# A change to a kernel

A Trainium2 kernel in Tile for eight cores. Each change is traced through the code before it is run; then its result is given, and at the end why.

## The inputs

From the reference program:

~~~python
D_MODEL = 1024
BATCH = 1
SEQ = 256
DEPTH = 2
CTX_LEN = 256
GRID_W = 64
N_MOD = 9
EPS = 1e-6
D_FF = 256 * (-(-(8 * D_MODEL // 3) // 256))
SSD_HEAD_DIM = 64
SSD_HEADS = D_MODEL // SSD_HEAD_DIM
SSD_INNER = SSD_HEADS * SSD_HEAD_DIM
SSD_GROUPS = 2
SSD_STATE = 128
SSD_CONV = 5
SSD_CHUNK = 128
CONV_DIM = SSD_INNER + 2 * SSD_GROUPS * SSD_STATE
POOL_WINDOWS = (2, 4, 8, 16)
N_POOL = len(POOL_WINDOWS)
POOL_WIDTH = D_MODEL
POOL_GROUP = POOL_WIDTH // N_POOL
MIX_A_WIDTH = SSD_INNER + POOL_WIDTH
IN_A = SSD_INNER + CONV_DIM + 2 * SSD_HEADS + POOL_WIDTH
NA_HEAD_DIM = 64
NA_HEADS = D_MODEL // NA_HEAD_DIM
NA_WIDTH = NA_HEADS * NA_HEAD_DIM
WIN_ROWS = 8
WIN_COLS = 16
COL_BLOCK = 16
COL_BAND = COL_BLOCK + WIN_COLS
N_EVEN = (DEPTH + 1) // 2
N_ODD = DEPTH // 2
kernel_name = 'hybrid_ssd_pool_natten_macaron_dit'
_drawn_inputs = setup_float32
def setup_float32(seed: int = 0) -> dict:
    key = jax.random.key(0)
    ks = jax.random.split(key, 26)
    f32 = jnp.float32
    D = D_MODEL
    def nrm(k, shape, scale):
        return jax.random.normal(k, shape, f32) * scale
    dt0 = jnp.exp(jax.random.uniform(ks[14], (N_EVEN, 2, SSD_HEADS), f32, math.log(1e-3), math.log(1e-1)))
    return {
        'x': nrm(ks[0], (BATCH, SEQ, D), 1.0),
        'c': nrm(ks[1], (BATCH, D), 1.0),
        'ctx': nrm(ks[2], (BATCH, CTX_LEN, D), 1.0),
        'c_ctx': nrm(ks[3], (D,), 1.0),
        'ada_w': nrm(ks[4], (DEPTH, D, N_MOD * D), D ** -0.5),
        'ada_b': nrm(ks[5], (DEPTH, N_MOD * D), 0.02),
        'norm_g': 1.0 + nrm(ks[6], (DEPTH, 3, D), 0.1),
        'ffn_w1': nrm(ks[7], (DEPTH, 2, D, D_FF), D ** -0.5),
        'ffn_w3': nrm(ks[8], (DEPTH, 2, D, D_FF), D ** -0.5),
        'ffn_w2': nrm(ks[9], (DEPTH, 2, D_FF, D), D_FF ** -0.5),
        'ssd_in_w': nrm(ks[10], (N_EVEN, D, IN_A), D ** -0.5),
        'ssd_conv_w': nrm(ks[11], (N_EVEN, SSD_CONV, CONV_DIM), SSD_CONV ** -0.5),
        'ssd_conv_b': nrm(ks[12], (N_EVEN, CONV_DIM), 0.02),
        'ssd_dt_bias': dt0 + jnp.log(-jnp.expm1(-dt0)),
        'ssd_a_log': jnp.log(jax.random.uniform(ks[13], (N_EVEN, 2, SSD_HEADS), f32, 1.0, 16.0)),
        'ssd_d': 1.0 + nrm(ks[15], (N_EVEN, SSD_HEADS), 0.1),
        'ssd_norm_g': 1.0 + nrm(ks[16], (N_EVEN, SSD_INNER), 0.1),
        'pool_w': nrm(ks[17], (N_EVEN, N_POOL, POOL_GROUP, POOL_GROUP), POOL_GROUP ** -0.5),
        'pool_scale': 1.0 + nrm(ks[18], (N_EVEN, POOL_WIDTH), 0.1),
        'mix_a_out_w': nrm(ks[19], (N_EVEN, MIX_A_WIDTH, D), MIX_A_WIDTH ** -0.5),
        'na_qkv_w': nrm(ks[20], (N_ODD, D, 3 * NA_WIDTH), D ** -0.5),
        'na_rpb': nrm(ks[21], (N_ODD, NA_HEADS, 2 * WIN_ROWS - 1, 2 * WIN_COLS - 1), 0.2),
        'na_out_w': nrm(ks[22], (N_ODD, NA_WIDTH, D), NA_WIDTH ** -0.5),
        'final_norm_g': 1.0 + nrm(ks[23], (D,), 0.1),
    }
def setup_float32(seed=0):
    import zlib
    import numpy as np
    out = dict(_drawn_inputs(seed))
    spreads = {}
    factors = {'ssd_conv_b': 7.458, 'ssd_d': 8.0, 'na_rpb': 5.56}
    for name, (base, spread) in spreads.items():
        noise = np.random.default_rng([zlib.crc32(name.encode()), seed]).standard_normal(out[name].shape)
        drawn = base * np.exp(spread * noise) if base else spread * noise
        out[name] = __import__('jax').numpy.asarray(drawn.astype(out[name].dtype))
    for name, factor in factors.items():
        out[name] = (out[name] * factor).astype(out[name].dtype)
    return out
def setup_inputs():
    return {k: jnp.asarray(v).astype(jnp.bfloat16) for k, v in setup_float32(0).items()}
~~~

## The kernel

This version passes the check below. Parts that the changes do not touch are left out, as marked.

~~~python
import numpy as np
import ml_dtypes
import concourse.bass as bass
from concourse import mybir
BF = mybir.dt.bfloat16
F32 = mybir.dt.float32
I32 = mybir.dt.int32
OP = mybir.AluOpType
AF = mybir.ActivationFunctionType
AX = mybir.AxisListType
W8 = ("core_a", "core_b", "hbm")
EPS = 1e-6
def input_shard_spec():
    return {
        "x": (None, None, W8),
        "ctx": (None, None, W8),
        "c": (None, W8),
        "c_ctx": (W8,),
        "ada_w": (None, W8, None),
        "norm_g": (None, None, W8),
        "ffn_w1": (None, None, None, W8),
        "ffn_w3": (None, None, None, W8),
# ... lines 23 to 28 left out
def _consts():
    i = np.arange(128)
    s, l = i[:, None], i[None, :]
    NEG = -30000.0
# ... lines 33 to 48 left out
def _pool_mats():
    t = np.arange(256)
    out = np.zeros((4, 256, 256), np.float32)
    for g, w in enumerate((2, 4, 8, 16)):
        lo = np.clip(t - w // 2, 0, 255)
        hi = np.clip(t + w - 1 - w // 2, 0, 255)
        tt = t[:, None]
        out[g] = ((tt >= lo[None]) & (tt <= hi[None])) / (hi - lo + 1)[None].astype(np.float32)
        out[g] -= np.eye(256)
    return out.reshape(1024, 256).astype(ml_dtypes.bfloat16)
def kernel(tc, ins, outs):
    from contextlib import ExitStack
    with ExitStack() as es:
        _body(tc, ins, outs, es)
class _Model:
    XL = 150.0
    def __init__(self):
        self.eng = dict.fromkeys(("PE", "ACT", "DVE", "POOL"), 0.0)
        self.fin = {}
        self.by = {}
        self.use = {}
        self.dma = 0.0
        self.tick = {}
        self.table = None
        self.read = {}
    def pe_cost(self, t, cols, rows, floor):
        k = int((t + 8650.0) // 3413.333)
        def warm(j):
            return self.tick.get(j - 1, 0) >= 3060
        c = cols * (0.833 if not warm(k) else 0.513 if warm(k - 1) else 0.427)
        self.tick[k] = self.tick.get(k, 0) + cols * rows / 128.0
        return max(c, floor)
    def when(self, name, e):
        t = self.fin.get(name, 0.0)
        return t + (0.0 if e == "PE" and self.by.get(name) == "PE" else self.XL)
    def record(self, e, op, out, srcs, extra):
        n = 1
# ... lines 86 to 96 left out
        if e == "PE":
            cols = n
            if any("float32" in str(x.dtype) for x in srcs):
                cols *= 4
            t = max(t, self.read.get(out.name, -self.XL) + self.XL)
            c = self.pe_cost(t, cols, srcs[0].shape[0], 27.0 if out.shape[0] == 128 else 80.0)
        elif e == "ACT":
            c = (50 if psum else 93) + 0.836 * n
            f = {"Exp": "e", "Tanh": "e", "Silu": "s", "Softplus": "l"}.get(str(extra).split(".")[-1])
            if f and f != self.table and not (f == "e" and str(extra).endswith("Tanh") and self.table == "s"):
                self.table = f
                c += 1283
        elif e == "DVE":
            half = not psum and all("float32" not in str(x.dtype) for x in list(srcs) + [out])
            c = 64 + n * (0.6 if half and op != "scalar_tensor_tensor" else 1.04)
            if psum and op == "scalar_tensor_tensor":
                c += 60
        else:
# ... lines 115 to 118 left out
        self.by[out.name] = e
        for x in srcs:
            self.use[x.name] = max(self.use.get(x.name, 0.0), t)
            if e != "PE":
                self.read[x.name] = max(self.read.get(x.name, 0.0), t)
    def exchange(self, dst, src, ns):
        t = max(self.eng["POOL"], self.fin.get(src.name, 0.0)) + 500.0
        t = max(t, self.dma) + ns
        self.dma = t
        self.fin[dst.name] = t + 250.0
        self.by[dst.name] = "DMA"
class _Eng:
    def __init__(self, real, e, model):
        self.__dict__.update(real=real, e=e, model=model)
    def __getattr__(self, op):
        f = getattr(self.real, op)
        if op == "dma_start" or not callable(f):
            return f
        def call(*a, **kw):
            r = f(*a, **kw)
            out = kw.get("out", a[0] if a else None)
            vals = list(a[1:] if "out" not in kw else a) + [v for k, v in kw.items() if k != "out"]
            srcs = [x for x in vals if hasattr(x, "name") and hasattr(x, "space")]
            extra = a[2] if op == "activation" and len(a) > 2 else None
            self.model.record(self.e, op, out, srcs, extra)
            import sys
            print("MD", r.ins.name, self.e, self.model.eng[self.e], out.name, file=sys.stderr)
            return r
        return call
class _Sched:
    def __init__(self, model):
        self.m = model
        self.tasks = []
        self.ev = set()
        self.idle = None
    def add(self, gen, prio, *deps):
        self.tasks.append([gen, prio, deps])
    def post(self, name):
        self.ev.add(name)
    def ready(self, deps):
        t = 0.0
        for d in deps:
            if isinstance(d, str):
                if d not in self.ev:
                    return None
            elif isinstance(d, int):
# ... lines 165 to 173 left out
    def run(self):
        while self.tasks:
            now = self.m.eng["PE"]
            best = None
            for k in self.tasks:
                r = self.ready(k[2])
                if r is not None:
                    key = (max(r, now + 40.0), k[1])
                    if best is None or key < best[0]:
                        best = (key, k)
            assert best is not None, "all tasks blocked"
            k = best[1]
            if self.idle is not None and best[0][0] - now > 400.0:
                self.idle(best[0][0] - 250.0)
            try:
                y = next(k[0])
            except StopIteration:
                self.tasks.remove(k)
                continue
            k[1], k[2] = y[0], y[1:]
def _body(tc, ins, outs, es):
    nc = tc.nc
    mdl = _Model()
    V, A, T, G = [
        _Eng(x, e, mdl) for x, e in ((nc.vector, "DVE"), (nc.scalar, "ACT"), (nc.tensor, "PE"), (nc.gpsimd, "POOL"))
    ]
    S = nc.sync
    wp = es.enter_context(tc.tile_pool(name="wp", bufs=1))
    ap = es.enter_context(tc.tile_pool(name="ap", bufs=1))
    adp = es.enter_context(tc.tile_pool(name="adp", bufs=3))
    pmm = es.enter_context(tc.tile_pool(name="pmm", bufs=1, space=bass.MemoryType.PSUM))
    psm = es.enter_context(tc.tile_pool(name="psm", bufs=2, space=bass.MemoryType.PSUM))
    pyy = es.enter_context(tc.tile_pool(name="pyy", bufs=1, space=bass.MemoryType.PSUM))
    sch = _Sched(mdl)
    NMM = 5
    ring = {}
    spare = set()
    def slot(t, tag, n):
        r = ring.setdefault(tag, [])
        r.append(t.name)
        if len(r) > n:
            mdl.fin["slot" + t.name] = mdl.use.get(r[-1 - n], 0.0) + 150.0
        return t
    def W(shape, dt, name):
        return wp.tile(shape, dt, name=name, tag=name)
    def B(shape, dt, tag, bufs=1):
        return slot(ap.tile(shape, dt, name=tag, tag=tag, bufs=bufs), tag, bufs)
    banks = [None] * NMM
    def free_banks():
        return [
            (0.0 if n is None else mdl.use.get(n, 0.0), k)
            for k, n in enumerate(banks)
            if n is None or n in spare or n in mdl.read
        ]
    sch.banks = free_banks
    def PM(dt=F32):
        f = free_banks()
        assert f, "no bank to write to"
        u, k = min(f)
        t = pmm.tile([128, 512 if dt == F32 else 1024], dt, name="mm", tag=f"mm{k}")
        if banks[k] is not None:
            mdl.fin["slot" + t.name] = u + 150.0
        banks[k] = t.name
        return t
    def PS(dt=F32):
        return slot(psm.tile([128, 512 if dt == F32 else 1024], dt, name="sm", tag="sm"), "sm", 2)
    cdram = nc.inline_tensor(_consts(), name="k_consts")
    pdram = nc.inline_tensor(_pool_mats(), name="k_pool")
    xin = {"l": W([128, 2, 128], BF, "xin_l"), "c": W([128, 2, 128], BF, "xin_c")}
    cst = W([128, 8 * 128 + 64], BF, "cst")
    cid = W([128, 256], BF, "cid")
    crow = W([2, 128], BF, "crow")
    vec = W([128, 128], BF, "vec")
    vecb = W([128, 128], BF, "vecb")
    hv = W([128, 10], BF, "hv")
    w13 = {}
    w13f = {}
    w2 = {}
    for i in range(2):
        for j in range(2):
            if (i, j) != (1, 1):
# ... lines 255 to 257 left out
                w13[i, j] = t[:, 0:5632].rearrange("p (u k f) -> p u k f", u=2, k=8)
                w2[i, j] = W([128, 3, 1024], BF, f"w2_{i}{j}")
    w13[1, 1] = w13[0, 0]
    w13f[1, 1] = w13f[0, 0]
    w2[1, 1] = w2[0, 0]
    inw = W([128, 8, 644], BF, "inw")
    plm = W([128, 2, 256], BF, "plm")
    plw = W([128, 256], BF, "plw")
    outw = W([128, 3, 1024], BF, "outw")
    qkv = inw[:, :, 0:384]
    now = outw[:, 0, :]
    pT = outw[:, 1:3, :].rearrange("p h (k q) -> p h k q", k=4)
    tt = W([14, 127], BF, "tt")
    nab = W([128, 2, 2, 4, 64], BF, "nab")
# ... lines 272 to 281 left out
    for t_, ns in ((crow, 2500.0), (xin["c"], 2800.0), (cid, 3300.0), (xin["l"], 3200.0), (vec, 6500.0)):
        mdl.fin[t_.name] = ns
    hist = []
    depth = [3]
# ... lines 286 to 289 left out
    def wload(out, in_, ns):
        i = S.dma_start(out=out, in_=in_)
        if len(hist) >= depth[0]:
            tc.add_manual_dep(
                i.ins,
                hist[-depth[0]].ins.name,
                mybir.DependencyInfo(mybir.DependencyClass.Sync, mybir.DependencyReason.DATA),
                reason="pace",
            )
        for g in gate_on:
            tc.add_manual_dep(
                i.ins,
                g.ins.name,
                mybir.DependencyInfo(mybir.DependencyClass.Sync, mybir.DependencyReason.DATA),
                reason="order",
            )
        gate_on.clear()
        hist.append(i)
        t = max(dma_t[0], mdl.eng["PE"])
        if len(lf) >= depth[0]:
            t = max(t, lf[-depth[0]] + 800.0)
        dma_t[0] = t + ns * 1.15
        lf.append(dma_t[0] + 1100.0)
        mdl.fin[out.name] = lf[-1]
        if smalls:
            o, x = smalls.pop(0)
            S.dma_start(out=o, in_=x)
        return lf[-1]
    def load_ada(i, j):
        t = adp.tile([128, 3072], BF, name="ada", tag="ada")
        for h in range(2):
            e = wload(
                t[:, h * 1536 : h * 1536 + 1536],
                ins["ada_w"][i, :, j * 1024 + h * 1536 : j * 1024 + h * 1536 + 1536],
                1180,
            )
        return t, e
# ... lines 327 to 335 left out
    )
    def load_ffn(i, j, after=()):
        for h in range(2):
            for n, nm in enumerate(("ffn_w1", "ffn_w3")):
                src = ins[nm][i, j].rearrange("(k p) f -> p k f", p=128)
                if after and after[2 * h + n] is not None:
                    gate_on.append(after[2 * h + n])
                wload(w13[i, j][:, n, 4 * h : 4 * h + 4, :], src[:, 4 * h : 4 * h + 4, :], 1090)
        src = ins["ffn_w2"][i, j]
        if after:
            return
        load_w2(i, j)
    def load_w2(i, j, after=None):
        src = ins["ffn_w2"][i, j]
        if after is not None:
            gate_on.append(after)
        for k in range(2):
            wload(w2[i, j][:, k, :], src[k * 128 : k * 128 + 128, :], 760)
        wload(w2[i, j][0:96, 2, :], src[256:352, :], 570)
    est = {}
    def early_loads(after):
        dma_t[0] = 7300.0
        load_ffn(0, 0, after)
    def early_loads2():
        dma_t[0] = 14500.0
# ... lines 361 to 383 left out
        iw = ins["ssd_in_w"][0].rearrange("(k p) f -> p k f", p=128)
        wload(inw[:, :, 128:256], iw[:, :, bass.ds(pid * 128 + 1024, 128)], 1456)
        wload(inw[:, :, 256:384], iw[:, :, bass.ds(g4 * 128 + 2048, 128)], 1456)
        wload(inw[:, :, 384:512], iw[:, :, bass.ds(g4 * 128 + 2304, 128)], 1456)
        wload(inw[:, :, 640:642], iw[:, :, bass.ds(pid * 2 + 2560, 2)], 448)
        wload(inw[:, :, 642:644], iw[:, :, bass.ds(pid * 2 + 2576, 2)], 448)
        est["prep"] = dma_t[0] + 2000
        wload(inw[:, :, 0:128], iw[:, :, bass.ds(pid * 128, 128)], 1456)
        wload(inw[:, :, 512:640], iw[:, :, bass.ds(pid * 128 + 2592, 128)], 1456)
        wload(plm[:], pdram[bass.ds(g2 * 256, 256), :].rearrange("(c p) l -> p c l", p=128), 364)
        wload(plw[:], ins["pool_w"][0].rearrange("g c d -> (g c) d")[bass.ds(pid * 128, 128), :], 200)
        wload(outw[:, 0:1, :], ins["mix_a_out_w"][0][bass.ds(pid * 128, 128), :].unsqueeze(1), 760)
        for k in range(2):
            wload(
                outw[:, 1 + k : 2 + k, :],
                ins["mix_a_out_w"][0][bass.ds(g2 * 256 + (1024 + k * 128), 128), :].unsqueeze(1),
                760,
            )
        load_ffn(0, 1)
        for o, x in smalls:
            S.dma_start(out=o, in_=x)
        smalls.clear()
    ada1 = []
    def late_loads():
        depth[0] = 1
        for j in (0, 3, 6):
            ada1.append(load_ada(1, j))
        load_ffn(1, 0)
        scr = nc.dram_tensor("na_scr", [14, 64 * 127], BF)
        S.dma_start(
            out=scr[:, :].rearrange("a (q u) -> a q u", u=127),
            in_=tt[:].unsqueeze(1).to_broadcast([14, 64, 127]),
        )
        for qr in range(4):
            for h in range(2):
                e0 = 7 * h + 3 - qr
                src = scr[e0 : e0 + 4, 63 : 63 + 64 * 126].rearrange("e (q u) -> q e u", u=126)[:, :, 0:64]
                S.dma_start(out=nab[64 * (qr % 2) : 64 * (qr % 2) + 64, h, qr // 2, :, :], in_=src)
        load_ffn(1, 1)
    def na_loads():
        qw = ins["na_qkv_w"][0].rearrange("(k p) f -> p k f", p=128)
        for j in (1, 2, 0):
            wload(qkv[:, :, j * 128 : (j + 1) * 128], qw[:, :, bass.ds(pid * 128 + j * 1024, 128)], 1456)
        wload(now, ins["na_out_w"][0], 760)
    def cc(n):
        return cst[:, n * 128 : (n + 1) * 128]
    U, L, GT, LT, MF, MB = [cc(n) for n in range(1, 7)]
    ID, ONE = cid[:, 0:128], cid[:, 128:256]
    TRI = (U, L)
    MASK = (MF, MB)
    DEC = (GT, LT)
    xdtp = {s: W([128, 2, 2, 256], BF, f"xdtp_{s}") for s in "cl"}
    hpd = {(s, c): W([128, 2, 256], BF, f"hpd_{s}{c}") for s in "cl" for c in range(2)}
    xpad = {(s, m): W([128, 260], BF, f"xpad_{s}{m}") for s in "cl" for m in range(3)}
    vpad = W([128, 4, 2, 128], BF, "vpad")
    qpad = W([128, 2, 256], BF, "qpad")
    hb = {s: W([128, 8, 256], BF, f"hb_{s}") for s in "cl"}
    rb = {s: W([128, 8, 256], BF, f"rb_{s}") for s in "cl"}
    ssb = [W([128, 8, 2], F32, f"ssb{n}") for n in range(13)]
    mdb = [W([128, 8, n], F32, f"mdb{k}") for k, n in enumerate((6, 12, 18))]
    fin = [W([128, 8, 128], BF, f"fin{t}") for t in range(2)]
    ssh = [W([128, 8, 1], F32, f"ssh{t}") for t in range(2)]
    ssb0 = W([128, 8, 4], F32, "ssb_0")
    shf = [W([128, 8, 4], BF, "shf0"), W([128, 8, 6], BF, "shf1")]
    shared = [hb[s][:] for s in "cl"] + [rb[s][:] for s in "cl"] + [t[:] for t in ssb] + [t[:] for t in mdb] + [t[:] for t in fin] + [t[:] for t in ssh] + [ssb0[:], shf[0][:], shf[1][:]]
    cc_ = es.enter_context(
        tc.collective(replica_groups=[list(range(8))], shared_outs=shared, sems=52)
    )
    sems = list(cc_.sems)
    import sys
    def LOG(*a):
        print("LOG", *a, file=sys.stderr)
    def gather(dst, src):
        mdl.exchange(dst, src, 1470.0 * dst.free_size() / 2048 if dst.free_size() >= 1024 else 40.0)
        LOG("ag" if dst.shape[-1] == 256 else "ag_small", mdl.fin[dst.name])
        sem = sems.pop(0)
        n = cc_.remote_dma_broadcast_einops(dst, src, remote_sem=sem, repeat="R p f -> S p R f")
        cc_.wait_inc(sem, n, acquire=[dst])
    def a2a(dst, src):
        mdl.exchange(dst, src, 1470.0 * dst.free_size() / 2048 if dst.free_size() >= 1024 else 140.0)
        LOG("a2a" if dst.shape[-1] == 256 else "a2a_small", mdl.fin[dst.name])
        sem = sems.pop(0)
        n = cc_.remote_dma_broadcast_einops(dst, src, remote_sem=sem, rearrange="R p S f -> S p R f")
        cc_.wait_inc(sem, n, acquire=[dst])
# ... lines 468 to 470 left out
    identf = W([128, 128], F32, "identf")
    p = PS(BF)
    T.transpose(p[:, 0:2], crow[:], ID[0:2, 0:2])
    A.activation(s2[:], p[:, 0:2], AF.Silu)
    V.tensor_copy(out=identf[:], in_=ID)
# ... lines 476 to 496 left out
    def mod_part(i, at, j0, nj, k, ns, prio):
        ps = PS()
        src = W([128, 8, nj, 2], F32, f"mds{k}")
        for t in range(nj * 8):
            col = (t % 24) * 128
            T.matmul(ps[:, 2 * t : 2 * t + 2], lhsT=at[t // 24][:, col : col + 128], rhs=s2[:], start=True, stop=True)
            if t % 24 == 23 and t + 1 < nj * 8:
                yield prio, at[(t + 1) // 24]
        modsrc[0] = V.tensor_copy(out=src[:], in_=ps[:, 0 : 16 * nj].rearrange("p (j q s) -> p q j s", j=nj, q=8))
        a2a(mdb[k][:], src[:].rearrange("p q j s -> p q (j s)"))
        yield 0.0, mdb[k]
        red = W([128, nj * 2], F32, f"mdr{k}")
        V.tensor_reduce(out=red[:], in_=mdb[k][:].rearrange("p r f -> p f r"), axis=AX.X, op=OP.add)
        V.tensor_tensor(
            out=mods[i][:, j0 : j0 + nj, :],
            in0=red[:].rearrange("p (j s) -> p j s", s=2),
            in1=vT[:, 9 * i + j0 : 9 * i + j0 + nj].unsqueeze(2).to_broadcast([128, nj, 2]),
            op=OP.add,
        )
        if k:
            js = (3, 6) if i == 0 else (0, 3, 6)
            sh = W([128, 2 * len(js)], BF, f"shs{i}")
            for q, j in enumerate(js):
                V.tensor_copy(out=sh[:, 2 * q : 2 * q + 2], in_=mods[i][:, j, :])
            gather(shf[i][:], sh[:])
        for n in ns:
            mod_finish(i, n)
        sch.post(f"mod{i}{ns[0]}")
    X = {}
    def load_x(s):
        p = PS(BF)
        for c in range(2):
            T.transpose(p[:, c * 128 : c * 128 + 128], xin[s][:, c, :], ID)
        X[s] = B([128, 256], F32, f"X{s}", bufs=2)
        V.tensor_copy(out=X[s][:], in_=p[:, 0:256])
    SI = {"l": 0, "c": 1}
# ... lines 533 to 549 left out
    def rstd_bcast(s, src, prio, *need):
        sq = B([128, 256], BF, "sq" + s)
        square(sq[:], src)
        yield 0.0, sq
        p = PS()
        for c in range(2):
            T.matmul(p[:, c : c + 1], lhsT=sq[:, c * 128 : c * 128 + 128], rhs=ONE[:, 0:1], start=True, stop=True)
        ss = B([128, 2], F32, "ss" + s)
        V.tensor_scalar(out=ss[:], in0=p[:, 0:2], scalar1=128 * EPS, scalar2=None, op0=OP.add)
# ... lines 559 to 563 left out
        V.tensor_reduce(out=tot[:], in_=dst[:].rearrange("p r f -> p f r"), axis=AX.X, op=OP.add)
        y = newton(tot[:], s)
        yield (0.0, y) + need
        p2 = PS()
        for c in range(2):
            T.matmul(
# ... lines 570 to 576 left out
    def first_stats():
        ps = PS()
        for q, s in enumerate("cl"):
            sq = B([128, 256], BF, "sq" + s)
# ... lines 581 to 593 left out
    def first_rstd():
        tot = W([128, 4], F32, "tot0")
        V.tensor_reduce(out=tot[:], in_=ssb0[:].rearrange("p r f -> p f r"), axis=AX.X, op=OP.add)
        y = newton(tot[:], "z", n=4)
        for q, s in enumerate("cl"):
            p2 = PS()
            for c in range(2):
                T.matmul(
# ... lines 602 to 608 left out
    def norm_gather(s, i, n, prio, first=False):
# ... lines 610 to 625 left out
    def stats(s, sq, ev):
        p = PS()
        for c in range(2):
            T.matmul(p[:, c : c + 1], lhsT=sq[:, c * 128 : c * 128 + 128], rhs=ONE[:, 0:1], start=True, stop=True)
        yield from stats_tail(s, p, ev)
    def stats_tail(s, p, ev):
        ss = B([128, 2], F32, "ss" + s)
        V.tensor_scalar(out=ss[:], in0=p[:, 0:2], scalar1=128 * EPS, scalar2=None, op0=OP.add)
# ... lines 634 to 638 left out
        V.tensor_reduce(out=tot[:], in_=dst[:].rearrange("p r f -> p f r"), axis=AX.X, op=OP.add)
# ... lines 640 to 655 left out
    def scale_gather(s, i, n, prio, warmf=None, need=None):
        k = SI[s]
        def send():
            h = B([128, 256], BF, "hloc" + s)
            V.tensor_scalar(out=h[:], in0=X[s][:], scalar1=gs[:, 3 * i + n, k : k + 1], scalar2=None, op0=OP.mult)
            gather(hb[s][:], h[:])
# ... lines 662 to 672 left out
    bT = {}
    def ffn_bias(i, j, prio):
        p = PS()
        c0 = 2 if i == 0 else 4 * j
        for m, M in enumerate((128, 128, 96)):
            for u in range(2):
                q = 2 * (2 * m + u)
                for k in range(8):
                    o = (u * 8 + k) * 352 + m * 128
                    T.matmul(
                        p[:, q : q + 2],
                        lhsT=w13f[i, j][:, o : o + 128],
                        rhs=shf[i][:, k, c0 : c0 + 2],
                        start=(k == 0),
                        stop=(k == 7),
                    )
                yield (prio,)
        b = W([128, 6, 2], F32, f"bT{i}{j}")
        V.tensor_copy(out=b[:, 0:4, :].rearrange("p a s -> p (a s)"), in_=p[:, 0:8])
        V.tensor_copy(out=b[0:96, 4:6, :].rearrange("p a s -> p (a s)"), in_=p[0:96, 8:12])
        bT[i, j] = b
        sch.post(f"b{i}{j}")
    def evac(out, in_):
        n = out.free_size()
        t = mdl.when(in_.name, "ACT")
        a = max(mdl.eng["ACT"], t) + 50 + 0.836 * n
        v = max(mdl.eng["DVE"], t) + 64 + 1.04 * n
        if a <= v:
            A.copy(out, in_)
        else:
            V.tensor_copy(out=out, in_=in_)
    def square(out, src):
        t = mdl.when(src.name, "ACT")
        if max(mdl.eng["ACT"], t) + 307.0 <= max(mdl.eng["DVE"], t) + 335.0:
            A.activation(out, src, AF.Square)
        else:
            V.tensor_tensor(out=out, in0=src, in1=src, op=OP.mult)
# ... lines 710 to 727 left out
    def ffn(s, i, j, prio, warmf=None, halves=False):
# ... lines 729 to 734 left out
        def first(m, M, p):
            sg = B([128, 256], BF, "sg", bufs=2)
            if not late:
                A.activation(sg[0:M, :], p[0:M, 0:256], AF.Silu)
                return sg
            t1 = B([128, 256], F32, "t1", bufs=2)
            V.tensor_tensor(out=t1[0:M, :], in0=p[0:M, 0:256], in1=rsb[s][0:M, :], op=OP.mult)
            A.activation(sg[0:M, :], t1[0:M, :], AF.Silu, bias=bT[i, j][0:M, 2 * m, k_ : k_ + 1])
            return sg
# ... lines 744 to 758 left out
        def known():
            ev = (f"b{i}{j}", f"r{s}{i}{n}")
            return sch.ready(ev) is not None and mdl.when(rsb[s].name, "DVE") < mdl.eng["PE"] + 300.0
# ... lines 762 to 797 left out
        def w2mm(o, dt, m):
            M = (128, 128, 96)[m]
            T.matmul(
                o,
                lhsT=w2[i, j][0:M, m, dt * 128 : dt * 128 + 128],
                rhs=hid[m][0:M, :],
                start=(m == 0),
                stop=(m == 2),
            )
# ... lines 807 to 830 left out
    def prep():
        p = PS(BF)
        T.transpose(p[:, 0:20], vecb[0:20, :], ID[0:20, 0:20])
        V.tensor_copy(out=vB[:], in_=p[:, 0:20])
        t0 = mdl.eng["PE"]
        for j in range(15):
            if j % 2:
                V.tensor_scalar(out=diag[:, j, :], in0=ID, scalar1=vB[:, j : j + 1], scalar2=None, op0=OP.mult)
            else:
                A.activation(diag[:, j, :], ID, AF.Copy, scale=vB[:, j : j + 1])
            yield 0.5, t0 + 400.0 * (j + 1)
        V.tensor_scalar(out=dcol[0:64, :], in0=hv[0:64, 8:9], scalar1=0.5, scalar2=None, op0=OP.mult)
        V.tensor_scalar(out=dcol[64:128, :], in0=hv[64:128, 9:10], scalar1=0.5, scalar2=None, op0=OP.mult)
        V.tensor_scalar(out=diagD[:], in0=ID, scalar1=dcol[:], scalar2=None, op0=OP.mult)
# ... lines 845 to 858 left out
        V.tensor_copy(out=mixb[:].rearrange("p u s -> p (u s)"), in_=p[:, 0:8])
        V.tensor_scalar(out=zb05[:], in0=mixb[:, 0, :], scalar1=0.5, scalar2=None, op0=OP.mult)
# ... lines 861 to 875 left out
    H = {}
    def head_view(ap3):
        return ap3.rearrange("p d (a b) -> p d a b", b=64)[:, :, 0:4:3, :]
# ... lines 879 to 886 left out
        V.scalar_tensor_tensor(out=num[:], in0=num[:], scalar=2.0, in1=ey[:], op0=OP.mult, op1=OP.mult)
        V.tensor_tensor(out=y1[:], in0=num[:], in1=y1[:], op=OP.add)
        V.scalar_tensor_tensor(out=dt[:], in0=raw[:], scalar=0.0, in1=y1[:], op0=OP.max, op1=OP.add)
        ndA = B([128, 2, 4], BF, "ndA" + s)
        V.tensor_tensor(out=ndA[:], in0=dt[:], in1=acoef[:].unsqueeze(1).to_broadcast([128, 2, 4]), op=OP.mult)
        dA = B([128, 2, 4], BF, "dA" + s)
        V.tensor_scalar(out=dA[:], in0=ndA[:], scalar1=-1.0, scalar2=None, op0=OP.mult)
        V.tensor_scalar(out=dt[:], in0=dt[:], scalar1=0.5, scalar2=None, op0=OP.mult)
# ... lines 895 to 903 left out
        V.scalar_tensor_tensor(out=wdt[:], in0=dec[:, :, 0:4], scalar=0.5, in1=dt[:], op0=OP.mult, op1=OP.mult)
# ... lines 905 to 952 left out
        V.tensor_tensor(out=tz[:], in0=pz[:, 0:256], in1=r[:], op=OP.mult)
# ... lines 954 to 959 left out
        V.scalar_tensor_tensor(out=zs[:], in0=zt[:], scalar=1.0, in1=zv[:], op0=OP.add, op1=OP.mult)
# ... lines 961 to 998 left out
    def mixer(s, prio):
# ... lines 1000 to 1046 left out
                def small(tag):
                    return B([128, 2, 4], F32, tag + s)
# ... lines 1049 to 1114 left out
        pst = pyy.tile([128, 512], F32, name="st", tag="st")
# ... lines 1116 to 1123 left out
        def S_(c, d):
            return pst[:, 256 * c + 128 * d : 256 * c + 128 * d + 128].rearrange("p (h e) -> p h e", h=2)
        def advance(prev, c, d, name):
            t = B([128, 2, 64], F32, "hadv", bufs=2)
            V.tensor_tensor(
                out=t[:],
                in0=prev,
                in1=dec[:, c, 4 + 2 * d : 6 + 2 * d].unsqueeze(2).to_broadcast([128, 2, 64]),
                op=OP.mult,
            )
            o = W([128, 2, 64], F32, name)
            V.tensor_tensor(out=o[:], in0=t[:], in1=S_(c, d), op=OP.add)
            return o
        def put(c, d, src):
            V.tensor_scalar(out=head_view(hpd[s, c][:])[:, d], in0=src, scalar1=0.5, scalar2=None, op0=OP.mult)
# ... lines 1139 to 1176 left out
        py = pyy.tile([128, 512], F32, name="py", tag="st")
# ... lines 1178 to 1195 left out
        V.scalar_tensor_tensor(out=yz[:], in0=py[:, 0:256], scalar=0.5, in1=zs[:], op0=OP.mult, op1=OP.mult)
# ... lines 1197 to 1201 left out
        V.scalar_tensor_tensor(out=yn[:], in0=yz[:], scalar=vT[:, 25:26], in1=r[:, 0:256], op0=OP.mult, op1=OP.mult)
# ... lines 1203 to 1205 left out
        def omm(p, q, e, m):
            T.matmul(
                p[:, e * 256 : e * 256 + 256],
                lhsT=outw[:, wk[m], q * 128 : q * 128 + 128],
                rhs=rhs[m],
                start=(m == 0),
                stop=(m == 2),
            )
# ... lines 1214 to 1232 left out
    vb = {s: W([128, 128], F32, f"vb_{s}") for s in "cl"}
    def nabias():
        V.tensor_tensor(
            out=nab[:].rearrange("p h t r c -> p (h t r) c"),
            in0=nab[:].rearrange("p h t r c -> p (h t r) c"),
            in1=cst[:, 1024:1088].unsqueeze(1).to_broadcast([128, 16, 64]),
            op=OP.add,
        )
    def kv_bias(prio):
        p = PS()
        for u in range(2):
            for k in range(8):
                T.matmul(
                    p[:, 2 * u : 2 * u + 2],
                    lhsT=qkv[:, k, u * 128 : u * 128 + 128],
                    rhs=shf[1][:, k, 2:4],
                    start=(k == 0),
                    stop=(k == 7),
                )
        V.tensor_copy(out=bqk[:].rearrange("p u s -> p (u s)"), in_=p[:, 0:4])
        yield (prio,)
        p = PS()
        for q, s in enumerate("lc"):
            for k in range(8):
                T.matmul(
                    p[:, q * 128 : q * 128 + 128],
                    lhsT=shf[1][:, k, 2 + q : 3 + q].to_broadcast([128, 128]),
                    rhs=qkv[:, k, 256:384],
                    start=(k == 0),
                    stop=(k == 7),
                )
            V.tensor_copy(out=vb[s][:], in_=p[:, q * 128 : q * 128 + 128])
        nabias()
        sch.post("bkv")
    def kv(s, prio):
# ... lines 1268 to 1292 left out
        V.tensor_tensor(out=tk[:], in0=pk[:, 0:256], in1=r[:], op=OP.mult)
# ... lines 1294 to 1309 left out
        for c in range(2):
            for hh in range(2):
                V.scalar_tensor_tensor(
                    out=vpad[:, k0 + c, hh, hh * 64 : hh * 64 + 64],
                    in0=pv[:, c * 128 + hh * 64 : c * 128 + hh * 64 + 64],
                    scalar=rtok[s][:, c : c + 1],
                    in1=vb[s][:, hh * 64 : hh * 64 + 64],
                    op0=OP.mult,
                    op1=OP.add,
                )
        yield (prio,) + ((qpad, kT[s]) if s == "l" else ())
    HG = "lc"
# ... lines 1322 to 1328 left out
    def down_half(i, j, t, hid, prio):
        y = B([128, 8, 128], BF, "ysrc" + HG[t])
        for d in range(0, 8, 4):
            p = PM()
            for e in range(4):
                for m, M in enumerate((128, 128, 96)):
                    T.matmul(
                        p[:, e * 128 : e * 128 + 128],
                        lhsT=w2[i, j][0:M, m, (d + e) * 128 : (d + e) * 128 + 128],
                        rhs=hid[m][0:M, :],
                        start=(m == 0),
# ... lines 1340 to 1345 left out
        a2a(rbh[t], y[:])
        sch.post(f"y{t}{i}{j}")
    def residual_half(t, i, n):
        r = rbh[t]
        yield 0.0, r
        p = PS()
        for q in range(8):
            T.matmul(p[:, 0:128], lhsT=ID, rhs=r[:, q, :], start=(q == 0), stop=(q == 7))
# ... lines 1354 to 1363 left out
    def newton1(tot, s):
        y = B([128, 1], F32, "ny0" + s)
        V.tensor_scalar(
            out=y[:].bitcast(I32), in0=tot.bitcast(I32), scalar1=-0.5, scalar2=1597463007.0, op0=OP.mult, op1=OP.add
        )
        for it, c in enumerate((-3.0, -12.0)):
            u = B([128, 1], F32, f"na{it}" + s)
            V.scalar_tensor_tensor(out=u[:], in0=y[:], scalar=tot, in1=y[:], op0=OP.mult, op1=OP.mult)
            z = B([128, 1], F32, f"ny{it + 1}" + s)
            V.scalar_tensor_tensor(out=z[:], in0=u[:], scalar=c, in1=y[:], op0=OP.add, op1=OP.mult)
            y = z
        return y
    def sumsq_half(t):
        sq = B([128, 128], BF, "sq" + HG[t])
        square(sq[:], Xh[t])
        return sq
    def send_sum(t, sq):
        p = PS()
        T.matmul(p[:, 0:1], lhsT=sq[:], rhs=ONE[:, 0:1], start=True, stop=True)
        ss = B([128, 1], F32, "ss" + HG[t])
        A.activation(ss[:], p[:, 0:1], AF.Copy, scale=256.0, bias=256 * 128 * EPS)
        dst = ssh.pop(0)
        gather(dst[:], ss[:])
        return dst
    def rstd_half(t, dst):
        tot = B([128, 1], F32, "tot" + HG[t])
        V.tensor_reduce(out=tot[:], in_=dst[:].rearrange("p r f -> p f r"), axis=AX.X, op=OP.add)
        return newton1(tot[:], HG[t])
    sqh = {}
    sent = []
    def stats_both(n):
        p = PS()
        for t in range(2):
            T.matmul(p[:, t : t + 1], lhsT=sqh[t][:], rhs=ONE[:, 0:1], start=True, stop=True)
        yield from stats_tail("l", p, f"r{n}")
    def send_half(t, n, warmf=None):
        h = B([128, 128], BF, "hloc" + HG[t])
        V.tensor_scalar(out=h[:], in0=Xh[t], scalar1=gs[:, 3 + n, 0:1], scalar2=None, op0=OP.mult)
        gather(hbh[t], h[:])
        if warmf is not None:
            A.activation(warm[:], warm[:], warmf)
        sqh[t] = sumsq_half(t)
        sent.append(n)
        if sent.count(n) == 2:
            sch.add(stats_both(n), 0.0, sqh[0], sqh[1])
    def scale_up(t, pp, hid):
# ... lines 1410 to 1418 left out
        def part(m):
            M = Ms[m]
            c0 = 256 * (m % 2)
            ts[m] = B([128, 2, 128], F32, ("t3", "t1", "t3")[m], bufs=2)
            V.tensor_tensor(
                out=ts[m][0:M],
                in0=pp[m // 2][0:M, c0 : c0 + 256].rearrange("p (u q) -> p u q", u=2),
                in1=r[0:M, tok].unsqueeze(1).to_broadcast([M, 2, 128]),
                op=OP.mult,
            )
            sg[m] = B([128, 128], BF, "sg", bufs=2)
            A.activation(sg[m][0:M, :], ts[m][0:M, 0, :], AF.Silu, bias=b[0:M, 2 * m, 0:1])
        def join(m):
            M = Ms[m]
            hd = B([128, 128], BF, f"hid{m}" + g)
            V.scalar_tensor_tensor(
                out=hd[0:M, :],
                in0=ts[m][0:M, 1, :],
                scalar=b[0:M, 2 * m + 1, 0:1],
                in1=sg[m][0:M, :],
                op0=OP.add,
                op1=OP.mult,
            )
            hid.append(hd)
        part(0)
        part(1)
        join(0)
        yield 0.0, f"u{t}2"
        yield 0.0, pp[1]
        part(2)
        join(1)
        join(2)
        sch.post(f"h{t}")
    def tail(t, prio):
        g = HG[t]
        tok = slice(t * 128, t * 128 + 128)
        yield prio, f"y{t}10"
        Xh[t] = X["l"][:, tok]
        yield from residual_half(t, 1, 0)
        send_half(t, 1, None if t else AF.Exp)
        h = hbh[t]
        yield prio, h
        p = PM()
        for u in range(2):
            for k in range(8):
                T.matmul(
                    p[:, u * 128 : u * 128 + 128],
                    lhsT=qkv[:, k, u * 128 : u * 128 + 128],
                    rhs=h[:, k, :],
                    start=(k == 0),
                    stop=(k == 7),
                )
        for k in range(8):
            T.matmul(p[:, 256:384], lhsT=h[:, k, :], rhs=qkv[:, k, 256:384], start=(k == 0), stop=(k == 7))
        yield 0.0, "bkv", "r1"
        yield 0.0, rsb["l"]
        r, y = rsb["l"], rtok["l"]
        kq = B([128, 2, 128], F32, "t1", bufs=2)
        V.tensor_tensor(
            out=kq[:],
            in0=p[:, 0:256].rearrange("p (u q) -> p u q", u=2),
            in1=r[:, tok].unsqueeze(1).to_broadcast([128, 2, 128]),
            op=OP.mult,
        )
        if t == 0:
            kT["l"] = W([128, 256], BF, "kT_l")
        A.activation(kT["l"][:, tok], kq[:, 1, :], AF.Identity, bias=bqk[:, 1, 0:1])
        for hh in range(2):
            r0 = hh * 64
            V.tensor_scalar(
                out=qpad[r0 : r0 + 64, hh, tok],
                in0=kq[r0 : r0 + 64, 0, :],
                scalar1=bqk[r0 : r0 + 64, 0, 0:1],
                scalar2=0.125,
                op0=OP.add,
                op1=OP.mult,
            )
        for hh in range(2):
            V.scalar_tensor_tensor(
                out=vpad[:, t, hh, hh * 64 : hh * 64 + 64],
                in0=p[:, 256 + hh * 64 : 320 + hh * 64],
                scalar=y[:, t : t + 1],
                in1=vb["l"][:, hh * 64 : hh * 64 + 64],
                op0=OP.mult,
                op1=OP.add,
            )
        sch.post(f"kv{t}")
        yield prio, "kv0", "kv1"
        yield prio, kT["l"], qpad
        sc = []
        for hh in range(2):
            ps = PM()
            lq = qpad[:, hh, tok]
            T.matmul(ps[:, 256:512], lhsT=lq, rhs=kT["c"][:], start=True, stop=True)
            T.matmul(ps[:, 0:256], lhsT=lq, rhs=kT["l"][:], start=True, stop=False)
            T.matmul(ps[:, 0:256], lhsT=ID, rhs=nab[:, hh, t].rearrange("p r c -> p (r c)"), start=False, stop=True)
            nm = B([128, 1], F32, f"nmax{hh}{t}")
            V.tensor_reduce(out=nm[:], in_=ps[:], axis=AX.X, op=OP.max, negate=True)
            pr = B([128, 512], BF, f"edec{hh}" + g)
            sm = B([128, 1], F32, f"psum{hh}{t}")
            A.activation(pr[:], ps[:], AF.Exp, bias=nm[:], accum_out=sm[:])
            sc.append((pr, sm))
        yield 0.0, sc[0][0]
        pn = []
        for hh, (pr, sm) in enumerate(sc):
            rc = B([128, 1], F32, f"rcp{hh}{t}")
            V.reciprocal(rc[:], sm[:])
            q = B([128, 512], BF, f"gdec{hh}" + g)
            V.tensor_scalar(out=q[:], in0=pr[:], scalar1=rc[:], scalar2=None, op0=OP.mult)
            pn.append(q)
        for hh in range(2):
            yield prio, pn[hh]
            pt = PS(BF)
            for k in range(4):
                T.transpose(pt[:, k * 128 : k * 128 + 128], pn[hh][:, k * 128 : k * 128 + 128], ID)
            evac(pT[:, hh, :, tok], pt[:, 0:512].rearrange("p (k q) -> p k q", k=4))
        yield prio, pT
        po = PM()
        for hh in range(2):
            for k in range(4):
                T.matmul(
                    po[:, 0:128],
                    lhsT=vpad[:, k, hh, :],
                    rhs=pT[:, hh, k, tok],
                    start=(hh == 0 and k == 0),
                    stop=(hh == 1 and k == 3),
                )
        oT = W([128, 128], BF, f"oT{t}")
        evac(oT[:], po[:, 0:128])
        yield prio, oT
        y = B([128, 8, 128], BF, "ysrc" + g)
        for d in range(0, 8, 4):
            p = PM()
            for e in range(4):
                T.matmul(
                    p[:, e * 128 : e * 128 + 128],
                    lhsT=now[:, (d + e) * 128 : (d + e) * 128 + 128],
                    rhs=oT[:],
                    start=True,
                    stop=True,
                )
            evac(y[:, d : d + 4, :].rearrange("p a b -> p (a b)"), p[:])
        a2a(rbh[t], y[:])
        yield from residual_half(t, 1, 1)
# ... lines 1563 to 1568 left out
        for m, M in enumerate((128, 128, 96)):
            if m != 1:
                pp.append(PM())
            p = pp[-1]
            c0 = 256 * (m % 2)
# ... lines 1574 to 1584 left out
            if m:
                sch.post(f"u{t}{m}")
            yield (prio,)
        yield prio, f"h{t}"
# ... lines 1589 to 1593 left out
        V.tensor_scalar(out=xg[:], in0=Xh[t], scalar1=vT[:, 24:25], scalar2=None, op0=OP.mult)
        p = PS(BF)
        T.transpose(p[:, 0:128], xg[:], ID)
        fs = W([128, 128], BF, f"fs{t}")
# ... lines 1598 to 1612 left out
    def keep_clock(until):
        f = free_banks()
        if len(f) < 2 or min(f)[0] + 200.0 > mdl.eng["PE"]:
            return
        p = PM()
        spare.add(p.name)
        while mdl.eng["PE"] < until:
            T.matmul(p[:, 0:128], lhsT=ID, rhs=ONE, start=True, stop=True)
    def stream_c():
# ... lines 1622 to 1632 left out
        yield from kv("c", 9)
        sch.post("kvc")
    def stream_l():
        yield from g["l"]
        yield from ffn("l", 0, 0, 2, AF.Exp)
        late_loads()
        sch.post("late")
        yield from scale_gather("l", 0, 1, 4, None, "mod01")
        yield from mixer("l", 4)
        na_loads()
        sch.post("naw")
        yield from scale_gather("l", 0, 2, 6)
        yield from ffn("l", 0, 1, 6)
        yield 1.0, "mod10"
        yield from scale_gather("l", 1, 0, 8)
        yield from ffn("l", 1, 0, 8, None, True)
    def mods0():
        yield from mod_part(0, [ada0[1][0], ada0[2][0]], 3, 6, 1, (1, 2), 0.7)
        yield 2.9, inw, shf[0]
        yield from mix_bias(2.9)
        yield 4.4, w2[0, 1], shf[0]
        yield from ffn_bias(0, 1, 4.4)
    def mods1():
        yield 4.5, "late"
        yield 4.5, ada1[0][0]
        yield from mod_part(1, [a[0] for a in ada1], 0, 9, 2, (0, 1, 2), 4.5)
        yield 5.5, w2[1, 0], shf[1]
        yield from ffn_bias(1, 0, 5.5)
        yield 6.5, "naw"
        yield 6.5, inw
        yield from kv_bias(6.5)
        yield 6.6, w2[1, 1]
        yield from ffn_bias(1, 1, 6.6)
    def prep_():
        yield from prep()
        sch.post("prep")
    with tc.manual_schedule():
        load_x("c")
        load_x("l")
        i1 = first_stats()
        for t in list(xpad.values()) + list(xdtp.values()) + list(hpd.values()) + [vpad, qpad]:
            G.memset(t[:], 0.0)
        p = PM(BF)
        T.transpose(p[:, 0:26], vec[0:26, :], ID[0:26, 0:26])
        V.tensor_copy(out=vT[:], in_=p[:, 0:26])
        V.tensor_scalar(out=vT[:, 18:26], in0=vT[:, 18:26], scalar1=32.0, scalar2=None, op0=OP.mult)
        mp = mod_part(0, [ada0[0][0]], 0, 3, 0, (0,), 0.0)
        next(mp)
        early_loads((None, i1, modsrc[0], None))
        first_rstd()
        for _ in mp:
            pass
        g = {}
        for s in "cl":
            g[s] = norm_gather(s, 0, 0, 1 if s == "c" else 2, True)
            next(g[s])
        early_loads2()
        sch.add(mods0(), 1.5, ada0[1][0])
        sch.add(prep_(), 0.5, est["prep"])
        sch.add(mods1(), 4.5)
# ... lines 1693 to 1696 left out
        sch.idle = keep_clock
        sch.run()
~~~

## The check

Each version is built for the chip and then run in the instruction-level simulator with its race detector on. The run must end, and the outputs must be finite and agree with the reference within bounds. A version can fail by a data race, a semaphore race, a deadlock, NaN or inf, wrong values, a read of memory that it has not written, or a refusal by the build. The simulator fills memory that was never written with NaN and refuses most reads of bytes that still belong to an earlier tile. Tile gives a tile its slot at its first write; tiles of one tag take their slots in the order in which the code first writes them, while other ready work may be reordered; a deadlock over slots is found when the kernel is built.

## Change 1, to the kernel above

~~~diff
--- before.py
+++ after.py
@@ -419,12 +419,12 @@
                 e0 = 7 * h + 3 - qr
                 src = scr[e0 : e0 + 4, 63 : 63 + 64 * 126].rearrange("e (q u) -> q e u", u=126)[:, :, 0:64]
                 S.dma_start(out=nab[64 * (qr % 2) : 64 * (qr % 2) + 64, h, qr // 2, :, :], in_=src)
-        load_ffn(1, 1)
     def na_loads():
         qw = ins["na_qkv_w"][0].rearrange("(k p) f -> p k f", p=128)
         for j in (1, 2, 0):
             wload(qkv[:, :, j * 128 : (j + 1) * 128], qw[:, :, bass.ds(pid * 128 + j * 1024, 128)], 1456)
         wload(now, ins["na_out_w"][0], 760)
+        load_ffn(1, 1)
     def cc(n):
         return cst[:, n * 128 : (n + 1) * 128]
     U, L, GT, LT, MF, MB = [cc(n) for n in range(1, 7)]
@@ -1468,6 +1468,7 @@
                     start=(k == 0),
                     stop=(k == 7),
                 )
+            yield (prio,)
         for k in range(8):
             T.matmul(p[:, 256:384], lhsT=h[:, k, :], rhs=qkv[:, k, 256:384], start=(k == 0), stop=(k == 7))
         yield 0.0, "bkv", "r1"
@@ -1493,15 +1494,6 @@
                 op0=OP.add,
                 op1=OP.mult,
             )
-        for hh in range(2):
-            V.scalar_tensor_tensor(
-                out=vpad[:, t, hh, hh * 64 : hh * 64 + 64],
-                in0=p[:, 256 + hh * 64 : 320 + hh * 64],
-                scalar=y[:, t : t + 1],
-                in1=vb["l"][:, hh * 64 : hh * 64 + 64],
-                op0=OP.mult,
-                op1=OP.add,
-            )
         sch.post(f"kv{t}")
         yield prio, "kv0", "kv1"
         yield prio, kT["l"], qpad
@@ -1518,6 +1510,16 @@
             sm = B([128, 1], F32, f"psum{hh}{t}")
             A.activation(pr[:], ps[:], AF.Exp, bias=nm[:], accum_out=sm[:])
             sc.append((pr, sm))
+        for hh in range(2):
+            V.scalar_tensor_tensor(
+                out=vpad[:, t, hh, hh * 64 : hh * 64 + 64],
+                in0=p[:, 256 + hh * 64 : 320 + hh * 64],
+                scalar=y[:, t : t + 1],
+                in1=vb["l"][:, hh * 64 : hh * 64 + 64],
+                op0=OP.mult,
+                op1=OP.add,
+            )
+        sch.post(f"v{t}")
         yield 0.0, sc[0][0]
         pn = []
         for hh, (pr, sm) in enumerate(sc):
@@ -1528,11 +1530,11 @@
             pn.append(q)
         for hh in range(2):
             yield prio, pn[hh]
-            pt = PS(BF)
+            pt = PM(BF)
             for k in range(4):
                 T.transpose(pt[:, k * 128 : k * 128 + 128], pn[hh][:, k * 128 : k * 128 + 128], ID)
             evac(pT[:, hh, :, tok], pt[:, 0:512].rearrange("p (k q) -> p k q", k=4))
-        yield prio, pT
+        yield prio, pT, "v0", "v1"
         po = PM()
         for hh in range(2):
             for k in range(4):
@@ -1658,11 +1660,11 @@
         yield from mod_part(1, [a[0] for a in ada1], 0, 9, 2, (0, 1, 2), 4.5)
         yield 5.5, w2[1, 0], shf[1]
         yield from ffn_bias(1, 0, 5.5)
-        yield 6.5, "naw"
-        yield 6.5, inw
-        yield from kv_bias(6.5)
-        yield 6.6, w2[1, 1]
-        yield from ffn_bias(1, 1, 6.6)
+        yield 8.5, "naw"
+        yield 8.5, inw
+        yield from kv_bias(8.5)
+        yield 11.5, w2[1, 1]
+        yield from ffn_bias(1, 1, 11.5)
     def prep_():
         yield from prep()
         sch.post("prep")
~~~

### Trace

1. Hunks in order.
 - `load_ffn(1, 1)` moves from the end of `late_loads` to the end of `na_loads`. It touches the `w13[0,0]` and `w2[0,0]` storage and the SP pacing.
 - In `tail`, `yield (prio,)` enters the `u` loop over bank tile `p`, columns 0:256.
 - The two `scalar_tensor_tensor` writes of `vpad[:, t]`, which read `p[:, 256:384]`, move from before `kv{t}` to after the score loop, followed by `sch.post(f"v{t}")`.
 - `pt = PS(BF)` becomes `pt = PM(BF)`, so tag `sm` becomes one of `mm0`..`mm4`.
 - The wait before `po` gains `"v0", "v1"`.
 - `mods1` priorities rise to 8.5 and 11.5.

2. The load move. Does `ffn_bias(1, 1)` read weights before they are requested? `stream_l` calls `na_loads()`, which now ends with `load_ffn(1, 1)`, then `sch.post("naw")`. `mods1` yields on `"naw"` before `kv_bias` and so before `ffn_bias(1, 1)`. The writes are therefore traced ahead of the reads under the same tile. The old readers in `ffn("l", 0, 0)` are traced before `late_loads()`. Whether `stream_c`'s use of `w13[0,0]` is also earlier depends on left-out lines, but the load only moves later. Closed.

3. The higher priorities in `mods1`. Could a consumer of `bkv` or `b11` starve? `run` picks the smallest `(max(r, now + 40), prio)`. When the others are blocked on events, the `mods1` task is the remaining ready one, and `assert best is not None` is not reached through it. `"bkv"` is awaited by `yield 0.0, "bkv", "r1"`. Only order shifts here.

4. The yield inside the `u` loop. Can another task take `p`'s bank between `u = 0` and `u = 1`? `free_banks` admits a bank only if `n is None or n in spare or n in mdl.read`. At that point nothing but the PE has touched `p`, so it is not in `mdl.read`. Each `u` group has finished its eight matmuls before the yield, so no accumulation group is open across it. Closed by the `free_banks` condition.

5. `vpad` ordering. `po` reads `vpad[:, k, hh, :]` for k = 0..3. Slots 0 and 1 are written by the two tails, and `yield prio, pT, "v0", "v1"` puts both writes ahead in the trace. The operands stay legal: `in0` is the only PSUM tensor, and `y` and `vb["l"]` are in SBUF, as before the move.

6. Lifetime of `p`. Previously nothing yielded and no bank was requested between `kq` (first read of `p`) and the two `vpad` writes (last reads). Now, after `V.tensor_tensor(out=kq[:], in0=p[:, 0:256]...)`, `record` runs `self.read[x.name] = ...` for `p`. From that instruction `n in mdl.read` is true and the bank counts as free, although columns 256:384 still have two readers to come. In between lie `yield prio, "kv0", "kv1"`, another yield, and two `ps = PM()` calls. Does `PM` choose that bank? It takes `min(f)`, the smallest `mdl.use`.

7. Run it by hand with `NMM = 5`. Tail 0 holds `p0` in bank a, tail 1 holds `p1` in bank b, and c, d, e are the others. Both must pass `kq` before either proceeds, since each waits on `kv0` and `kv1`. Take tail 0 as first to resume (the other order is the mirror image).
 - hh = 0: c, d, e were last read by earlier work, before the `kq` instructions; a spare bank from `keep_clock` has use 0.0. One of them is taken, say c.
 - hh = 1: next oldest, d.
 - Then DVE reads `p0` for `vpad[:, 0]`. Use of a moves past the two reductions. `v0` is posted.

8. Tail 1 now enters its score loop.
 - hh = 0: the oldest is e, whether idle or spare.
 - hh = 1: free are a (time of the `vpad` writes of tail 0), c and d (time of tail 0's `tensor_reduce` and `Exp`), e (time of tail 1's own `tensor_reduce` and `Exp`), and b (time of `kq1`). DVE model time only rises, and `kq1` was issued before `kv1` was posted, hence before all the others. The minimum is b, the bank of `p1`.
 If tail 0 instead runs ahead to `pt = PM(BF)`, that call takes e and the next request takes b, so the new `PM` only brings the hit earlier. If one of c, d, e were unavailable, b or a would be picked sooner still.

9. Does the model guard this? `mdl.fin["slot" + t.name] = u + 150.0` only sets an estimated time, and u is the `kq1` time. It does not know of the pending `vpad` reads. `assert f` concerns an empty list only. No printed line excludes b.

10. What the instructions then do. The new tile has tag `mm{k}` of b with `bufs=1`. Its first write is `T.matmul(ps[:, 256:512], ...)` in tail 1, hh = 1. That write needs the slot, and the slot is released only after every accessor of `p1`, including the two `scalar_tensor_tensor` reads of `p[:, 256 + hh * 64 : ...]`. Those reads are written after `V.tensor_reduce(out=nm[:], in_=ps[:], ...)` for the same `ps`, on the same engine. The Trainium skill's PSUM page says VectorE's queue is strict FIFO. So the matmul waits for the reads, the reads sit behind the reduction, and the reduction waits for the matmul: a cycle.

11. Could reordering break it? The body runs under `tc.manual_schedule()`, and the printed order is matmul, reduction, `vpad` reads. For the reads to come first, DVE work would have to be moved ahead of the reduction; no printed line asks for that. If the `pt` path hits b instead, PE's transposes wait for tail 1's `vpad` reads, while those lie behind tail 1's reductions, whose score matmuls come later in PE order. That is a cycle as well.

12. `pt` as a `PM(BF)` tile: 1024 × 2 bytes is 2048 bytes, one bank, and `PM(BF)` is already used for `vT`. Size and dtype close here.

13. Weighing. Loads, event names and `vpad` ordering hold. The fault is that a bank becomes allocatable at its first non-PE read, while the change leaves a second read of `p` beyond two further bank requests. With five banks and two tails, the choice of b follows from the use times. `ready` and part of `record` are not visible, which leaves a small doubt about the exact times. The forecast is a slot cycle that the build reports as a deadlock.

Verdict before the run: it deadlocks (chance of passing: 7 in 100).

### Result

The version deadlocked.

~~~text
concourse.bass_interp.DeadlockException: Deadlock detected!
Tile mm_2891 (needed by I-2892, InstMatmult from kernel.py::138) is waiting for a slot of tag 'mm4' of pool 'pmm' (bufs=1); all of that tag's slots are held by mm_2769.
If the tiles on a line above must be live at the same time, raise bufs= for their tag or give some of them another tag.
Core 0, ins I-2893, InstMatmult from kernel.py::138 deadlocked waiting for instruction I-2892, InstMatmult from kernel.py::138 to start in instruction I-2893
Core 0, ins I-2894, InstMatmult from kernel.py::138 deadlocked waiting for instruction I-2893, InstMatmult from kernel.py::138 to start in instruction I-2894
Core 0, ins I-2901, InstTensorScalarPtr from kernel.py::138 deadlocked waiti
~~~

## Trying a fix

Steps 6 to 10 found it. mm_2769, holder of mm4, fits a tail's p; mm_2891, first written by I-2892, fits ps; I-2901 fits a deferred vpad read, though its line is cut. The repair must keep p's bank out of free_banks until both vpad reads are written.

~~~diff
--- before.py
+++ after.py
@@ -209,4 +209,5 @@
     ring = {}
     spare = set()
+    pinned = set()
     def slot(t, tag, n):
         r = ring.setdefault(tag, [])
@@ -224,5 +225,5 @@
             (0.0 if n is None else mdl.use.get(n, 0.0), k)
             for k, n in enumerate(banks)
-            if n is None or n in spare or n in mdl.read
+            if n not in pinned and (n is None or n in spare or n in mdl.read)
         ]
     sch.banks = free_banks
@@ -1460,4 +1461,5 @@
         yield prio, h
         p = PM()
+        pinned.add(p.name)
         for u in range(2):
             for k in range(8):
@@ -1520,4 +1522,5 @@
                 op1=OP.add,
             )
+        pinned.discard(p.name)
         sch.post(f"v{t}")
         yield 0.0, sc[0][0]
~~~

PM can no longer choose either p before its last read is written, so the cycle cannot form. Two pins leave three of five banks; each score tile is read before the next PM call, and one tail running ahead holds at most two unread pp tiles beside the other's pin. The new risk is a left-out bank count in ready, or a second fault in the moved loads. Both seem small. Chance of passing: 86 in 100.

The patched version passed the check.

The pass bears out that the refused slot came from a tail's `p` being offered too early; it does not show which tail, and the version was not run on a chip. The patch cures the fault for the check and keeps every hunk of the change. It gives up `p`'s bank between `kq` and the last `vpad` read. Writing the two reads before `sch.post(f"kv{t}")` again would also mend it, at the cost of that hunk. The try's count of two `pp` tiles beside the other tail's pin describes a state that cannot occur: a tail waits for `v0` and `v1` before `po`, and each pin is dropped before its `v` event is posted.

## Why change 1 failed

Tile frees a slot only after the last accessor of the tile in it, and each `mm` tag has one slot. `free_banks`, the kernel's own list, goes by the first read by an engine other than PE. The two rules agreed on `p` before the change, because no bank request lay between its first read and its last. The order under `tc.manual_schedule()` likely stands as written, so nothing moved the late reads forward.

On a chip. The build stops while the instructions are being ordered, so no program exists and nothing reaches a chip.

The trace in hindsight. Steps 6 and 10 decided it: the early eligibility of `p`'s bank, then the circle through VectorE's order. Step 6 holds on both sides of the change.

Step 8's choice of tail 1's second score tile rests on model times, and `ready` and part of `record` are left out. The result settles that a held `mm` bank was requested; the message does not say which tail or which request. Step 2 leaned on unseen `stream_c`. The patched version keeps the moved loads, the priorities and `pt = PM(BF)`.

To carry over. When a read of a PSUM tile is moved behind further bank requests, check what makes the hand-written allocator call that bank free: a first-read test frees it while the later read is still to come.
